# Transformer block: gated linear attention, softmax attention, cross-attention and MLP

A Trainium2 kernel in Tile, and a series of changes to it. Each change is traced through the code, then its result is given.

The kernel runs one block on 512 tokens: gated linear attention (`Gla`) and biased softmax attention (`Pair`) write the eight `mix` tiles, then come the output projection, cross-attention and the MLP. Most large projections use fp16 high and low halves, three matmuls per k tile (high by high and the two cross products), accumulated in the three `pg` and five `ps` PSUM banks. The tensor engine keeps program order through `manual_schedule`; the other engines' ready work may be reordered, and semaphores are generated from tile accesses. Projections are generators queued in `fill`, and `fill(n)` places n of their steps between the parts of the attention code. Weights pass through five `wst` and ten `whl` slots, staged a few entries ahead by `W.get`.

## The inputs

The reference program's inputs, by name, type and shape:

~~~text
x: float32 [1, 512, 1024]
mem: float32 [1, 256, 1024]
rp_table: float32 [32, 8]
norm_mix: float32 [1, 1024]
w_in: float32 [1, 1024, 3088]
w_gate_up: float32 [1, 16, 256]
b_gate: float32 [1, 256]
g_norm: float32 [1, 128]
w_out: float32 [1, 1024, 1024]
norm_xattn: float32 [1, 1024]
norm_mem: float32 [1, 1024]
w_xq: float32 [1, 1024, 1024]
w_xkv: float32 [1, 1024, 2048]
w_xo: float32 [1, 1024, 1024]
norm_mlp: float32 [1, 1024]
w_up: float32 [1, 1024, 4096]
w_down: float32 [1, 4096, 1024]
norm_final: float32 [1024]
~~~

## The kernel

This version passes the check below. Parts that the changes do not touch are left out, as marked.

~~~python
import math
from contextlib import ExitStack
import concourse.bass as bass
import concourse.tile as tile
from concourse import mybir
from concourse.masks import make_identity
from concourse._compat import with_exitstack
F16 = mybir.dt.float16
F32 = mybir.dt.float32
I32 = mybir.dt.int32
AF = mybir.ActivationFunctionType
ALU = mybir.AluOpType
AX = mybir.AxisListType
P = 128
T = 512
M = 256
KT = 8
EPS = 1e-6
NEG = -1e30
SW = 64.0
SA = 16.0
SP = 4096.0
SH = 1.0 / 16
NDIST = 384
LOOK = 3
LOOK_MLP = 5
LOOK_MEM = 6
UP = (
# ... lines 29 to 35 left out
):
    nc = tc.nc
    PE, ACT, DVE, POOL = nc.tensor, nc.scalar, nc.vector, nc.gpsimd
    PSUM = bass.MemoryType.PSUM
    ctx.enter_context(tc.manual_schedule(engines={mybir.EngineType.PE}))
    ACT.preload_act_table_set("natural_log_exp_and_others")
    pc = ctx.enter_context(tc.tile_pool(name="pc", bufs=1))
    pw = ctx.enter_context(tc.tile_pool(name="pw", bufs=1))
    pa = ctx.enter_context(tc.tile_pool(name="pa", bufs=8))
    pst = ctx.enter_context(tc.tile_pool(name="pst", bufs=2))
    psum = ctx.enter_context(tc.tile_pool(name="psum", bufs=1, space=PSUM))
    pdr = ctx.enter_context(tc.tile_pool(name="pdr", bufs=1, space=bass.MemoryType.DRAM))
    def bank(tag, bufs, name):
        return psum.tile([P, 512], F32, tag=tag, bufs=bufs, name=name)
    def gbank(name):
        return bank("pg", 3, name)
    def sbank(name):
        return bank("ps", 5, name)
    csb = pc.tile([P, 352], F32, name="csb")
    mks = [csb[:, 32 * i:32 * i + 32] for i in range(3)]
    wgu = csb[:, 96:352]
    gsb = pc.tile([P, 48], F32, name="gsb")
    nc.sync.dma_start(gsb, gains)
    ones = pc.tile([P, P], F32, name="ones")
    POOL.memset(ones, 1.0)
    ident = pc.tile([P, P], F32, name="ident")
    make_identity(nc, ident)
    one_c = ones[:, 0:1]
    eps_c = pc.tile([P, 1], F32, name="eps_c")
    POOL.memset(eps_c, EPS)
    gneg = pc.tile([P, 48], F32, name="gneg")
    DVE.tensor_scalar(gneg, gsb, -0.5, None, op0=ALU.mult)
    G_MIX, G_X, G_MEM, G_MLP, G_FIN, G_BG, G_GN = 0, 8, 16, 24, 32, 40, 42
    class Weights:
        def __init__(self):
            self.order = []
            self.done = 0
            self.tiles = {}
        def add(self, key, src, width=1024):
            self.order.append((key, src, width))
        def stage(self, width=1024):
            return pw.tile([P, width], F32, tag="wst", bufs=5, name=f"wst{self.done}")
        def load(self, src, width=1024):
            stg = self.stage(width)
            nc.sync.dma_start(stg, src)
            return stg
        def pieces(self, n):
# ... lines 83 to 85 left out
            wt = pw.tile([P, 2, width], F16, tag="whl", bufs=10, name=f"whl{self.done}")
# ... lines 87 to 95 left out
        def ahead(self, upto):
            while self.done < min(upto, len(self.order)):
                key, src, _ = self.order[self.done]
                if key[0] == "mem":
                    self.done += 1
                    src(self.load)
                    continue
                for _ in self.pieces(1):
                    pass
        def get(self, key, look=LOOK):
            pos = next(i for i, o in enumerate(self.order) if o[0] == key) if key not in self.tiles else self.tiles[key][0]
            self.ahead(pos + 1 + look)
            return self.tiles[key][1]
        def add_unit(self, m, j):
            a = {}
            def plain(r, c):
                def f():
                    a[r, c] = self.load(w_down[4 * (m + 4 * (r - 1)) + j + 2 * (c - 1)])
                    return a[r, c]
                return f
            def s3():
                a[2, 1] = plain(2, 1)()
                DVE.tensor_tensor(a[1, 1], a[1, 1], a[2, 1], op=ALU.subtract)
                return a[1, 1]
            def s1():
                a[2, 2] = plain(2, 2)()
                DVE.tensor_tensor(a[2, 1], a[2, 1], a[2, 2], op=ALU.add)
                return a[2, 1]
            def s2():
                DVE.tensor_tensor(a[1, 1], a[2, 2], a[1, 1], op=ALU.subtract)
                return a[1, 1]
            def s4():
                DVE.tensor_tensor(a[1, 2], a[1, 2], a[1, 1], op=ALU.subtract)
                return a[1, 2]
# ... lines 130 to 134 left out
            def plain():
                a["x"] = self.load(w_up[f])
                return a["x"]
            def s3():
                a["y"] = self.load(w_up[f + 16])
                DVE.tensor_tensor(a["x"][:, x1], a["x"][:, x1], a["y"][:, x1], op=ALU.subtract)
                return a["x"][:, x1]
            def s1():
                DVE.tensor_tensor(a["y"][:, x1], a["y"][:, x1], a["y"][:, x2], op=ALU.add)
                return a["y"]
            def s24():
                DVE.tensor_tensor(a["x"][:, x1], a["y"][:, x2], a["x"][:, x1], op=ALU.subtract)
                DVE.tensor_tensor(a["x"][:, x2], a["x"][:, x2], a["x"][:, x1], op=ALU.subtract)
                return a["x"]
# ... lines 149 to 156 left out
    W = Weights()
# ... lines 158 to 181 left out
    for j in range(2):
# ... lines 183 to 188 left out
        for m in range(4):
            W.add_unit(m, j)
    def gemm_steps(ps, key, act, c0=0, c1=T, kts=range(8), start=True, stop=True, base=0, look=LOOK, **kw):
        wt = W.get(key, look).rearrange("p s (k c) -> p s k c", k=8)
        kts = list(kts)
        for i, kt in enumerate(kts):
            a = act[base + kt]
            st, sp = start and i == 0, stop and i == len(kts) - 1
            PE.matmul(ps, wt[:, 0, kt, :], a[:, 0, c0:c1], start=st, stop=False, **kw)
            PE.matmul(ps, wt[:, 0, kt, :], a[:, 1, c0:c1], start=False, stop=False, **kw)
            PE.matmul(ps, wt[:, 1, kt, :], a[:, 0, c0:c1], start=False, stop=sp, **kw)
            yield
    def gemm(*a, **k):
        for _ in gemm_steps(*a, **k):
            pass
    def gemm_tok_steps(ps, keys, act, t0, look=LOOK):
        ws = [W.get(k, look).rearrange("p s (k c) -> p s k c", k=2) for k in keys]
        for kt in range(8):
            w = ws[kt // 2]
            a = act[kt]
            st, sp = kt == 0, kt == 7
            PE.matmul(ps, a[:, 0, t0:t0 + P], w[:, 0, kt % 2, :], start=st, stop=False)
            PE.matmul(ps, a[:, 0, t0:t0 + P], w[:, 1, kt % 2, :], start=False, stop=False)
            PE.matmul(ps, a[:, 1, t0:t0 + P], w[:, 0, kt % 2, :], start=False, stop=sp)
            yield
    class Fill:
        def __init__(self):
            self.q = []
        def add(self, *gens):
            self.q.extend(gens)
# ... lines 219 to 225 left out
        def until(self, left):
            while len(self.q) > left:
                self(1)
        def drain(self):
            self(1 << 30)
    fill = Fill()
    def split(dst_h, dst_l, src, scale):
        ACT.activation(dst_h, src, AF.Copy, scale=scale)
        DVE.scalar_tensor_tensor(dst_l, src, scale, dst_h, op0=ALU.mult, op1=ALU.subtract)
    def rstd_neg2(ssq, n, dim, nm, out=None):
        y = pst.tile([P, 512], F32, tag="ny", bufs=1, name=f"y{nm}")[:, :n]
        w = pst.tile([P, 512], F32, tag="nw", bufs=2, name=f"w{nm}")[:, :n]
        ACT.activation(w, ssq, AF.Ln, scale=1.0 / dim)
        ACT.activation(y, w, AF.Exp, scale=-0.5)
        ACT.activation(w, y, AF.Square)
        DVE.scalar_tensor_tensor(w, ssq, 1.0 / dim, w, op0=ALU.mult, op1=ALU.mult)
        o = w if out is None else out
        DVE.scalar_tensor_tensor(o, w, 3.0, y, op0=ALU.subtract, op1=ALU.mult)
        return o
    rstds = {}
    def norm_steps(xs, n, gcol, dst, c0, ssq, nm, inplace=False, keep=None):
        w = rstds[nm] = rstd_neg2(ssq, n, 1024, nm)
        for kt in range(8):
            y = xs[kt] if inplace else keep[kt] if keep else pst.tile([P, 256], F32, tag="yn", bufs=4, name=f"yn{nm}_{kt}")
# ... lines 250 to 252 left out
    def norm_split(*a, **k):
        for _ in norm_steps(*a, **k):
            pass
    class SumSq:
        def __init__(self, acc, name):
            self.acc, self.n, self.name, self.i = acc, acc.shape[1], name, 0
        def add(self, src, eng=None):
            def square(dst):
                if eng is None:
                    ACT.activation(dst, src, AF.Square)
                else:
                    eng.tensor_tensor(dst, src, src, op=ALU.mult)
            if self.i == 0:
                square(self.acc)
            else:
                sq = pst.tile([P, 512], F32, tag="sq", bufs=2, name=f"sq{self.name}_{self.i}")[:, :self.n]
                square(sq)
                E = POOL if self.name[0] == "f" else DVE
                if self.i == 1:
                    E.tensor_scalar(self.acc, self.acc, 1024 * EPS / P, None, op0=ALU.add)
                E.tensor_tensor(self.acc, self.acc, sq, op=ALU.add)
            self.i += 1
        def total(self, last=None, between=None):
            ps = sbank(f"ssq{self.name}")[:, :self.n]
            PE.matmul(ps, ones, self.acc, start=True, stop=last is None)
            if last is not None:
                if between is not None:
                    between()
                sq = pst.tile([P, 512], F32, tag="sq", bufs=2, name=f"sq{self.name}_l")[:, :self.n]
# ... lines 282 to 284 left out
    def sums(name, *parts):
        acc = pst.tile([P, 512], F32, tag="acc", bufs=1, name=f"acc{name}")
        return [SumSq(acc[:, a:b], f"{name}{a}") for a, b in parts]
    HALVES = ((0, T // 2), (T // 2, T))
    sx = ExitStack()
    px = sx.enter_context(tc.tile_pool(name="px", bufs=1, side="right"))
    kx = [px.tile([P, 2, M], F16, name=f"kx{n}") for n in range(8)]
    vx = [px.tile([P, 2, 1024], F16, name=f"vx{n}") for n in range(2)]
    sm = ExitStack()
    pm = sm.enter_context(tc.tile_pool(name="pm", bufs=1, side="right"))
    mixf = [pm.tile([P, T], F32, name=f"mix{n}") for n in range(8)]
    mix = [m.bitcast(F16).rearrange("p (s t) -> p s t", s=2) for m in mixf]
    s1 = ExitStack()
    p1 = s1.enter_context(tc.tile_pool(name="p1", bufs=1))
    SX = 4.0
    IX = -0.5 / (SW * SX)
    act0 = [pa.tile([P, 2, T], F16, tag="act", name=f"act0_{k}") for k in range(8)]
    wx = p1.tile([P, T], F32, name="wx")
    wxt = pc.tile([P, 4], F32, name="wxt")
    gx = pc.tile([P, 8], F32, name="gx")
    DVE.tensor_scalar(gx, gsb[:, G_MIX:G_MIX + 8], SX, None, op0=ALU.mult)
    s2 = ExitStack()
    pg = s2.enter_context(tc.tile_pool(name="pgla", bufs=1, reuse_waits="tile"))
    def tmp(nm):
        return p1.tile([P, T], F32, tag="yx", bufs=3, name=nm)
# ... lines 310 to 315 left out
    xf = [p1.tile([P, T], F32, tag="qk" if k < 6 else "va", bufs=6 if k < 6 else 4, name=f"xf{k}") for k in range(8)]
    accs = [pst.tile([P, 512], F32, tag=t, bufs=n, name=f"accx{i}") for i, (t, n) in enumerate((("acc", 1), ("nw", 2)))]
    gps = [(sbank if i < 3 else gbank)(f"g{i}") for i in range(4)]
    for j in range(4):
        for i, _ in enumerate(W.pieces(2)):
            k = 2 * j + i
            nc.sync.dma_start(xf[k], x_t[:, k, :])
            ACT.activation(act0[k][:, 0, :], xf[k], AF.Copy, scale=gx[:, k:k + 1])
            DVE.scalar_tensor_tensor(act0[k][:, 1, :], xf[k], gx[:, k:k + 1], act0[k][:, 0, :], op0=ALU.mult, op1=ALU.subtract)
            acc = accs[k // 4]
            sq = acc if k % 4 == 0 else pst.tile([P, 512], F32, tag="sq", bufs=2, name=f"sqx{k}")
            ACT.activation(sq, xf[k], AF.Square)
            if k == 0:
                POOL.tensor_scalar(acc, acc, 1024 * EPS / P, None, op0=ALU.add)
            elif k % 4:
                DVE.tensor_tensor(acc, acc, sq, op=ALU.add)
    nc.sync.dma_start(csb, consts)
    for j in range(4):
        w = W.tiles["gqk", j][1].rearrange("p s (k n c) -> p s k n c", k=2, n=4)
        for i in range(2):
            x = act0[2 * j + i]
            for n, ps in enumerate(gps):
                for a, b in ((0, 0), (0, 1), (1, 0)):
                    PE.matmul(ps, w[:, a, i, n, :], x[:, b, :], start=(j == 0 and i == 0 and a == 0 and b == 0),
                              stop=(j == 3 and i == 1 and a == 1), skip_group_check=True)
            if (j, i) == (3, 0):
                tot = sbank("ssx")
                for m, acc in enumerate(accs):
                    PE.matmul(tot, ones, acc, start=m == 0, stop=m == 1)
                rstd_neg2(tot, T, 1024, "x", wx)
    W.ahead(7)
    def evict(dst, ps, scale):
        DVE.scalar_tensor_tensor(dst, ps, scale * IX, wx, op0=ALU.mult, op1=ALU.mult)
    for n, ps in enumerate(gps):
        t = (gq, gk)[n % 2][n // 2] = pg.tile([P, T], F32, name=f"gqk{n}")
        evict(t, ps, (0.125, 1.0)[n % 2])
    IS = 1.0 / (SW * SA)
    rmask = tmp("rmask")
    POOL.memset(rmask, 1.0)
    POOL.memset(rmask.rearrange("p (n t) -> p n t", t=P)[:, :, 0:1], 0.0)
    psg = gbank("glr")
    wg = W.get("glr").rearrange("p s (k c) -> p s k c", k=8)
    for i in range(2):
        for a, b in ((0, 0), (0, 1), (1, 0)):
            for j in range(4):
                kt = 2 * j + i
                PE.matmul(psg[32 * j:32 * j + 32, :], wg[:, a, kt, :], act0[kt][:, b, :],
                          start=(i == 0 and a == 0 and b == 0), stop=(i == 1 and a == 1),
                          tile_position=(0, 32 * j), skip_group_check=True)
    glr = pg.tile([P, T], F32, tag="gz", bufs=5, name="glr")
    evict(glr, psg, 1.0)
    def v3(t, s):
        return t.rearrange("p (n t) -> p n t", t=s)
    def vg_steps(t):
        ps = gbank(f"vg{t}")
        yield from gemm_tok_steps(ps, [("vg", j) for j in range(4)], act0, t * P, 5)
        vg[t] = pg.tile([P, 512], F32, name=f"vgs{t}")
        ACT.activation(vg[t], ps, AF.Copy, scale=wxt[:, t:t + 1])
    def va_steps(t):
        ps = gbank(f"va{t}")
        yield from gemm_tok_steps(ps, [("va", j) for j in range(4)], act0, t * P)
        va[t] = p1.tile([P, 2, 512], F16, tag="va", bufs=4, name=f"vas{t}")
        split(va[t][:, 0, :], va[t][:, 1, :], ps, wxt[:, t:t + 1])
    aq, ak = {}, {}
    def qk_steps(p):
        for lst, col, sc in ((aq, 0, 0.125), (ak, 4, 1.0)):
            ps = gbank(f"qk{col + p}")
            yield from gemm_steps(ps, ("tt", col + p), act0)
            nm = f"qks{col + p}"
            lst[p] = p1.tile([P, 2, T], F16, tag="qk", bufs=6, name=nm) if p < 3 else pt.tile([P, 2, T], F16, name=nm)
            y = tmp(f"qkf{col + p}")
            evict(y, ps, SA * sc)
            split(lst[p][:, 0, :], lst[p][:, 1, :], y, 1.0)
    SM = 4.0
    EM = -0.5 * SA / (SW * SM)
    actm = [mix[k // 2][:, k % 2, :].rearrange("p (s t) -> p s t", s=2) for k in range(8)]
    gmem = pc.tile([P, 8], F32, name="gmem")
    DVE.tensor_scalar(gmem, gsb[:, G_MEM:G_MEM + 8], SM, None, op0=ALU.mult)
    wmt = pc.tile([P, 2], F32, name="wmt")
    wm = pg.tile([P, M], F32, name="wm")
    accm = pst.tile([P, 512], F32, tag="acc", bufs=1, name="accm")
    def mem_half(j):
        def f(load):
# ... lines 399 to 403 left out
            for i in range(2):
# ... lines 405 to 408 left out
                else:
                    sq = pst.tile([P, 512], F32, tag="sq", bufs=2, name=f"sqm{j}{i}")
# ... lines 411 to 414 left out
    def memsum_steps():
        psm = sbank("ssm")[:, :M]
        PE.matmul(psm, ones, accm[:, :M], start=True, stop=False)
        PE.matmul(psm, ones, accm[:, M:], start=False, stop=True)
        rstd_neg2(psm, M, 1024, "m", wm)
        yield
# ... lines 421 to 426 left out
    def xk_steps(n):
        ps = gbank(f"xk{n}")[:, :M]
        for i, _ in enumerate(gemm_steps(ps, ("xk", n), actm, c1=M, look=LOOK_MEM)):
            if i % 2:
                yield
        kf = pst.tile([P, M], F32, tag="yn", bufs=4, name=f"kf{n}")
        DVE.scalar_tensor_tensor(kf, ps, EM, wm, op0=ALU.mult, op1=ALU.mult)
        split(kx[n][:, 0, :], kx[n][:, 1, :], kf, 1.0)
    def xv_steps(c, t):
        ps = gbank(f"xv{c}{t}")
        yield from gemm_tok_steps(ps, [("xv", 4 * c + j) for j in range(4)], actm, t * P, LOOK_MEM)
        cs = slice(c * 512, c * 512 + 512)
        split(vx[t][:, 0, cs], vx[t][:, 1, cs], ps, wmt[:, t:t + 1])
    def rg_steps(h):
        ps = gbank(f"rg{h}")
        yield from gemm_steps(ps, ("tt", 8 + h), act0)
        x = tmp(f"rgx{h}")
        e, u = (pst.tile([P, 512], F32, tag=t, bufs=2, name=f"rg{t}{h}") for t in ("sq", "nw"))
        evict(x, ps, 1.0)
        ACT.activation(e, x, AF.Exp, scale=-1.0)
        DVE.tensor_scalar(e, e, 1e30, None, op0=ALU.min)
# ... lines 448 to 450 left out
        DVE.scalar_tensor_tensor(u, e, 2.0, u, op0=ALU.subtract, op1=ALU.mult)
        DVE.scalar_tensor_tensor(x, x, -1.0, u, op0=ALU.mult, op1=ALU.mult)
        DVE.tensor_tensor(x, x, mixf[4 + h], op=ALU.mult)
        split(mix[4 + h][:, 0, :], mix[4 + h][:, 1, :], x, 1.0)
    class Gla:
        def zl(self, nm):
            return pg.tile([P, T], F32, tag="gz", bufs=5, name=f"{nm}_{self.pr}")
        def __init__(self, pr):
            self.pr = pr
            bg = gsb[:, G_BG + pr:G_BG + pr + 1]
            psz = sbank(f"z{pr}")
            PE.matmul(psz, wgu[:, pr * P:pr * P + P], glr, start=True, stop=True)
            g = self.g = pg.tile([P, T], F32, tag="gg", bufs=1, name=f"g{pr}")
            DVE.tensor_scalar(g, psz, bg, 0.0, op0=ALU.add, op1=ALU.min)
            e = pg.tile([P, T], F32, tag="ge", bufs=1, name=f"e{pr}")
            ACT.activation(e, psz, AF.Abs, bias=bg)
            ACT.activation(e, e, AF.Exp, scale=-1.0)
            ACT.activation(e, e, AF.Ln, bias=one_c)
            DVE.tensor_tensor(g, g, e, op=ALU.subtract)
            b = self.b = pg.tile([P, T], F32, tag="gb", bufs=2, name=f"b{pr}")
            DVE.tensor_tensor_scan(b, rmask, g, 0.0, op0=ALU.mult, op1=ALU.add)
            DVE.tensor_scalar(e, g, -320.0, None, op0=ALU.max)
            DVE.tensor_tensor_scan(g, rmask, e, 0.0, op0=ALU.mult, op1=ALU.add)
        def dref(self, src, s, ref, nm):
            d = pg.tile([P, T], F32, tag="gd", bufs=2, name=f"{nm}_{self.pr}")
            n = T // s
            DVE.tensor_tensor(v3(d, s), v3(src, s), v3(src, s)[:, :, ref:ref + 1].to_broadcast([P, n, s]), op=ALU.subtract)
            return d
        def prep_fine(self):
            q, k = gq[self.pr], gk[self.pr]
            d = self.dref(self.g, 8, 3, "dF")
            qF, kF = self.zl("qF"), self.zl("kF")
            ACT.activation(qF, d, AF.Exp, scale=1.0 / 16)
            ACT.activation(kF, d, AF.Exp, scale=-1.0 / 16)
            DVE.tensor_tensor(qF, qF, q, op=ALU.mult)
            DVE.tensor_tensor(kF, kF, k, op=ALU.mult)
            return kF, qF
        def prep_level(self, s):
            q, k = gq[self.pr], gk[self.pr]
            d = self.dref(self.b, 2 * s, s - 1, f"d{s}")
            dv, qv, kv = v3(d, 2 * s), v3(q, 2 * s), v3(k, 2 * s)
            if s <= 16:
                qz, kz = self.zl(f"qz{s}"), self.zl(f"kz{s}")
                POOL.memset(v3(qz, 2 * s)[:, :, :s], 0.0)
                POOL.memset(v3(kz, 2 * s)[:, :, s:], 0.0)
            else:
                qz = kz = self.zl(f"z{s}")
            qzv, kzv = v3(qz, 2 * s), v3(kz, 2 * s)
            ACT.activation(qzv[:, :, s:], dv[:, :, s:], AF.Exp, scale=1.0 / 16)
            ACT.activation(kzv[:, :, :s], dv[:, :, :s], AF.Exp, scale=-1.0 / 16)
            DVE.tensor_tensor(qzv[:, :, s:], qzv[:, :, s:], qv[:, :, s:], op=ALU.mult)
            DVE.tensor_tensor(kzv[:, :, :s], kzv[:, :, :s], kv[:, :, :s], op=ALU.mult)
            return kz, qz
        def banks(self):
            self.psl = [sbank(f"psL{self.pr}{hh}") for hh in range(2)]
        def small(self, off, kq):
            kk, qq = kq
            for J in range(4):
                for m in range(4):
                    for hh in range(2):
                        r, c = slice(64 * hh, 64 * hh + 64), J * P + 32 * m
                        PE.matmul(self.psl[hh][32 * m:32 * m + 32, off + J * 32:off + J * 32 + 32], kk[r, c:c + 32],
                                  qq[r, c:c + 32], start=True, stop=True,
                                  tile_position=(64 * hh, 32 * m), skip_group_check=True)
        def mid(self, z):
            for J in range(4):
                for m in range(2):
                    for hh in range(2):
                        r, c, o = slice(64 * hh, 64 * hh + 64), J * P + 64 * m, 384 + J * 32
                        PE.matmul(self.psl[hh][64 * m:64 * m + 32, o:o + 32], z[r, c:c + 32],
                                  z[r, c + 32:c + 64], start=True, stop=True,
                                  tile_position=(64 * hh, 64 * m), skip_group_check=True)
        def large(self, z):
            ps64 = sbank(f"ps64_{self.pr}")
            for J in range(4):
                for hh in range(2):
                    r, c = slice(64 * hh, 64 * hh + 64), J * P
                    PE.matmul(ps64[r, J * 64:J * 64 + 64], z[r, c:c + 64], z[r, c + 64:c + 128],
                              start=True, stop=True, tile_position=(64 * hh, 64 * hh), skip_group_check=True)
            adg = self.adg = pg.tile([P, 8, P], F32, tag="adg", bufs=1, name=f"adg{self.pr}")
            POOL.memset(adg, 0.0)
            ac = pg.tile([P, 8, 32], F32, tag="ac", bufs=1, name=f"ac{self.pr}")
            for hh in range(2):
                a4 = ac[:, 4 * hh:4 * hh + 4, :]
                d4 = adg[:, 4 * hh:4 * hh + 4, :]
                mb = [mk.unsqueeze(1).to_broadcast([P, 4, 32]) for mk in (mks[0], mks[1].bitcast(I32), mks[2].bitcast(I32))]
                p4 = [self.psl[hh][:, o:o + P].rearrange("p (n t) -> p n t", t=32) for o in (0, 128, 256, 384)]
                DVE.tensor_tensor(a4, p4[0], mb[0], op=ALU.mult)
                DVE.copy_predicated(a4, mb[1], p4[1])
                DVE.copy_predicated(a4, mb[2], p4[2])
                for m in range(2):
                    r = slice(64 * m, 64 * m + 32)
                    ACT.copy(d4[r, :, 64 * m + 32:64 * m + 64], p4[3][r, :, :])
                ACT.copy(d4[0:64, :, 64:128], ps64[64 * hh:64 * hh + 64, 0:256].rearrange("p (n t) -> p n t", t=64))
            for m in range(4):
                r = slice(32 * m, 32 * m + 32)
                DVE.tensor_copy(adg[r, :, r], ac[r, :, :])
        def prep_cross(self):
            q, k, b = gq[self.pr], gk[self.pr], self.b
            kc = self.kc = self.zl("kc")
            d = self.dref(b, P, P - 1, "dc")
            ACT.activation(kc[:, :384], d[:, :384], AF.Exp, scale=-1.0 / 16)
            DVE.tensor_tensor(kc[:, :384], kc[:, :384], k[:, :384], op=ALU.mult)
            et = self.et = pg.tile([P, 4], F32, tag="et", bufs=1, name=f"et{self.pr}")
            ACT.activation(et, v3(b, P)[:, :, P - 1], AF.Exp, scale=1.0 / 16)
            qb = self.qb = self.zl("qb")
            ACT.activation(qb[:, :384], b[:, 128:512], AF.Exp, scale=1.0 / 16)
            DVE.tensor_tensor(qb[:, :384], qb[:, :384], q[:, 128:512], op=ALU.mult)
        def keys(self):
            ps = sbank(f"kT{self.pr}")
            for J in range(3):
                PE.transpose(ps[:, J * P:J * P + P], self.kc[:, J * P:J * P + P], ident)
            self.kT = pg.tile([P, 384], F32, tag="kT", bufs=1, name=f"kT{self.pr}")
            ACT.copy(self.kT, ps[:, 0:384])
        def states(self):
            ps = sbank(f"st{self.pr}")
            for J in range(3):
                for hh in range(2):
                    h = 2 * self.pr + hh
                    PE.matmul(ps[64 * hh:64 * hh + 64, J * P:J * P + P], self.kT[:, J * P + 64 * hh:J * P + 64 * hh + 64],
                              vg[J][:, h * P:h * P + P], start=True, stop=True,
                              tile_position=(0, 64 * hh), skip_group_check=True)
            st = self.st = pg.tile([P, 384], F32, tag="st", bufs=1, name=f"st{self.pr}")
            ACT.copy(st[:, 0:P], ps[:, 0:P])
            for J in (1, 2):
                c = slice(J * P, J * P + P)
                DVE.scalar_tensor_tensor(st[:, c], st[:, J * P - P:J * P], self.et[:, J:J + 1], ps[:, c], op0=ALU.mult, op1=ALU.add)
        def outp(self):
            self.po = [sbank(f"go{2 * self.pr + hh}") for hh in range(2)]
            for hh in range(2):
                h = 2 * self.pr + hh
                for J in range(4):
                    PE.matmul(self.po[hh][:, J * P:J * P + P], vg[J][:, h * P:h * P + P], self.adg[:, hh * 4 + J, :],
                              start=J == 0, stop=False, skip_group_check=True)
            for J in range(1, 4):
                for hh in range(2):
                    r = slice(64 * hh, 64 * hh + 64)
                    PE.matmul(self.po[hh][:, J * P:J * P + P], self.st[r, J * P - P:J * P], self.qb[r, J * P - P:J * P],
                              start=False, stop=J == 3, skip_group_check=True)
            self.sq = []
            for hh in range(2):
                sq = pg.tile([P, T], F32, tag="gd", bufs=2, name=f"gsq{2 * self.pr + hh}")
                ACT.activation(sq, self.po[hh], AF.Square)
                self.sq.append(sq)
        def norm(self, hh):
            h = 2 * self.pr + hh
            pv = sbank(f"gss{h}")
            PE.matmul(pv, ones, self.sq[hh], start=True, stop=True)
            v = pg.tile([P, T], F32, tag="gd", bufs=2, name=f"gv{h}")
            ACT.activation(v, pv, AF.Identity, bias=eps_c, scale=1.0 / (P * SA * SA))
            w = rstd_neg2(v, T, 1.0, f"g{h}")
            DVE.scalar_tensor_tensor(mixf[4 + h], self.po[hh], gneg[:, G_GN:G_GN + 1], w, op0=ALU.mult, op1=ALU.mult)
    bscr = pdr.tile([8, P, T], F32, name="bscr")
    def table():
        oh = tmp("oh")[0:33, :NDIST]
        nc.sync.dma_start(oh, onehot)
        rpt = pc.tile([33, 8], F32, name="rpt")
        POOL.memset(rpt, 1.0)
        nc.sync.dma_start(rpt[0:32, :], rp)
        psb = sbank("bv")
        PE.matmul(psb[0:8, 0:NDIST], rpt, oh, start=True, stop=True)
        bvec = tmp("bvec")[0:8, :NDIST]
        DVE.tensor_copy(bvec, psb[0:8, 0:NDIST])
        bscr1 = pdr.tile([8, NDIST], F32, name="bscr1")
        nc.gpsimd.dma_start(bscr1, bvec)
        nc.gpsimd.dma_start(
            bass.AP(tensor=bscr.tensor, offset=bscr.offset, ap=[[P * T, 8], [T + 1, P], [1, NDIST]]),
            bass.AP(tensor=bscr1.tensor, offset=bscr1.offset, ap=[[NDIST, 8], [0, P], [1, NDIST]]),
        )
    bias = {}
    def load_bias(p):
        bias[p] = []
        for hh in range(2):
            h = 2 * p + hh
            bq = (pt if p % 2 else p1).tile([P, T], F32, tag="bq", bufs=2, name=f"bq{h}")
            nc.sync.dma_start(bq[:, 256:], bscr[h, :, 127:383])
            POOL.tensor_copy(bq[:, :256], bq[:, 256:257].to_broadcast([P, 256]))
            bias[p].append(bq)
    fill.add(*[vg_steps(t) for t in range(4)], qk_steps(0), qk_steps(1), memsum_steps())
    fill.add(xk_steps(0), xk_steps(1), memrow_steps(), *[xk_steps(n) for n in range(2, 8)])
    fill.add(*[xv_steps(c, t) for c in range(2) for t in range(2)])
    fill(7)
    gl = [Gla(0), Gla(1)]
    pw_ = sbank("wxt")
    for t in range(4):
        PE.transpose(pw_[:, t * P:t * P + P], wx[:, t * P:t * P + P], ident)
    DVE.tensor_scalar(wxt, pw_.rearrange("p (n t) -> p n t", t=P)[:, :, 0], SA * IX, None, op0=ALU.mult)
    for pr in range(2):
        G = gl[pr]
        f, z8 = G.prep_fine(), G.prep_level(8)
        fill(24 if pr == 0 else 8)
        G.banks()
        G.small(0, f)
        z16 = G.prep_level(16)
        fill(4)
        G.small(128, z8)
        z32 = G.prep_level(32)
        fill(4)
        G.small(256, z16)
        z64 = G.prep_level(64)
        fill(6)
        G.mid(z32[0])
        G.prep_cross()
        fill(6)
        G.large(z64[0])
        if pr == 0:
            table()
        fill(6)
        G.keys()
        fill(6)
        G.states()
        if pr == 1:
            load_bias(0)
        fill(6)
        G.outp()
        fill(6)
        for hh in range(2):
            G.norm(hh)
            fill(4)
# ... lines 670 to 674 left out
    pt = s3.enter_context(tc.tile_pool(name="patt", bufs=1, reuse_waits="tile"))
    class Pair:
        def __init__(self, p):
            self.p, self.pr = p, {}
            self.bq = bias.pop(p)
            self.sm = pt.tile([P, 3, 4, 2], F32, tag="sm4", bufs=2, name=f"sm4_{p}")
        def score(self, qt):
            p = self.p
            n = P * (qt + 1)
            pss = [sbank(f"s{p}_{qt}_{hh}")[:, :n] for hh in range(2)]
            qs = slice(qt * P, qt * P + P)
            for i, (a, b) in enumerate(((0, 0), (0, 1), (1, 0))):
                for hh, ps in enumerate(pss):
                    r = slice(64 * hh, 64 * hh + 64)
                    PE.matmul(ps, aq[p][r, a, qs], ak[p][r, b, :n], start=i == 0, stop=i == 2)
            mx, ng, sm = (self.sm[:, i, qt, :] for i in range(3))
            for hh, ps in enumerate(pss):
                s = self.pr[qt, hh] = pt.tile([P, n], F32, tag=f"p{qt}", bufs=2, name=f"p{p}_{qt}_{hh}")
# ... lines 693 to 703 left out
        def parts(self, qt):
            if qt == 3:
                self.pq = [pt.tile([P, 2, 10, P], F16, tag="pq", bufs=3, name=f"pq{self.p}_{hh}") for hh in range(2)]
# ... lines 707 to 716 left out
        def trans(self):
            self.ph = []
            for hh in range(2):
                pT = pt.tile([P, 20, P], F16, tag="pT", bufs=3, name=f"pT{self.p}_{hh}")
                nc.sync.dma_start(pT, self.pq[hh].rearrange("p s n t -> p (s n t)"), transpose=True)
                self.ph.append(pT.rearrange("p (s n) t -> p s (n t)", s=2))
    def attn_out(pair):
        p = pair.p
        ps = sbank(f"o{p}")
        offs = (0, 512, 1024, 896)
        for kt in range(4):
            n = T - P * kt
            for a, b in ((0, 0), (0, 1), (1, 0)):
                for hh in range(2):
                    h = 2 * p + hh
                    PE.matmul(ps[64 * hh:64 * hh + 64, P * kt:T], va[kt][:, a, 64 * h:64 * h + 64],
                              pair.ph[hh][:, b, offs[kt]:offs[kt] + n],
                              start=(kt == 0 and a == 0 and b == 0), stop=(kt == 3 and a == 1),
                              tile_position=(0, 64 * hh), skip_group_check=True)
        split(mix[p][:, 0, :], mix[p][:, 1, :], ps, 1.0 / SP)
    NPRE = 4
    early = {}
    def early_steps():
        for kts in ((0, 1, 4, 5), (6,), (7,)):
            for n in range(NPRE):
                if n not in early:
                    early[n] = sbank(f"out{n}")
                yield from gemm_steps(early[n], ("out", n), mix, 0, T, kts, start=kts[0] == 0, stop=False, skip_group_check=True)
    def residual_steps(nm, act, hf, ssq):
        c0 = hf * HT
        ns = range(8)
        if nm == "out":
            ns = range(NPRE, 8)
            if hf == 0:
                for n in range(NPRE):
                    yield from gemm_steps(early[n], (nm, n), act, 0, T, (2, 3), start=False, skip_group_check=True)
                    DVE.scalar_tensor_tensor(xr[n], early[n], IS, xr[n], op0=ALU.mult, op1=ALU.add)
                    for i in range(2):
                        ssq[i].add(xr[n][:, i * HT:i * HT + HT])
        for n in ns:
            ps = gbank(f"{nm}{n}_{hf}")[:, :HT]
            yield from gemm_steps(ps, (nm, n), act, c0, c0 + HT)
            xs = xr[n][:, c0:c0 + HT]
            DVE.scalar_tensor_tensor(xs, ps, IS, xs, op0=ALU.mult, op1=ALU.add)
            ssq[hf].add(xs)
    xr = [None] * 8
    def load_xr():
        for k in range(8):
            xr[k] = pa.tile([P, T], F32, tag="act", name=f"xr{k}")
            nc.sync.dma_start(xr[k], x_t[:, k, :])
    HT = T // 2
    ssq = sums("out", *HALVES)
    fill.add(qk_steps(2), *[va_steps(t) for t in range(4)], qk_steps(3), *[rg_steps(h) for h in (1, 2, 3)])
    pairs = {}
    for i in range(5):
        if i < 4:
            pairs[i] = Pair(i)
            if i < 3:
                load_bias(i + 1)
        if i in (2, 3):
            fill.until({2: 4, 3: 3}[i])
        if i == 4:
            fill.drain()
            load_xr()
            fill.add(early_steps(), residual_steps("out", mix, 0, ssq))
        for g in range(4):
            if i < 4:
                pairs[i].score(3 - g)
                fill(8 if (i, g) == (0, 0) else (5, 6, 5, 3)[i])
            elif g > 0:
                fill(4)
        if 1 <= i < 4:
            if i == 1:
                fill.until(4)
            fill((0, 4, 0, 4)[i])
            attn_out(pairs.pop(i - 1))
        if i < 4:
            pairs[i].trans()
            fill((4, 0, 0, 0)[i])
    fill(6)
    attn_out(pairs.pop(3))
    s3.close()
    s1.close()
    pb = ctx.enter_context(tc.tile_pool(name="pb", bufs=8, reuse_waits="tile"))
    def new_act(nm):
        return [pb.tile([P, 2, T], F16, tag="act2", name=f"{nm}{k}") for k in range(8)]
    def normed(nm, hf, ssq, gcol, dst, keep=None):
        c0 = hf * HT
        norm_split([xr[k][:, c0:c0 + HT] for k in range(8)], HT, gcol, dst, c0, ssq, f"{nm}{hf}", keep=keep)
    s4 = ExitStack()
    pq = s4.enter_context(tc.tile_pool(name="pq", bufs=8, reuse_waits="tile"))
    act2 = new_act("act2_")
    fill.drain()
    fill.add(residual_steps("out", mix, 1, ssq))
    fill(7)
    tot = ssq[0].total()
# ... lines 813 to 815 left out
    qx = [pq.tile([P, 2, T], F16, tag="qx", name=f"qx{n}") for n in range(8)]
    ox = [pq.tile([P, 2, T], F16, tag="ox", name=f"ox{n}") for n in range(8)]
    def xq_steps(hf):
        c0 = hf * HT
        for n in range(8):
            ps = gbank(f"xq{n}_{hf}")[:, :HT]
            yield from gemm_steps(ps, ("xq", n), act2, c0, c0 + HT)
            split(qx[n][:, 0, c0:c0 + HT], qx[n][:, 1, c0:c0 + HT], ps, 1.0 / (16.0 * SW))
    class XHead:
        def __init__(self, h, hf):
            self.h, self.c0, self.nm = h, hf * HT, f"{h}_{hf}"
        def score(self):
# ... lines 828 to 837 left out
            sm = pq.tile([P, 6], F32, tag="xsm", bufs=3, name=f"xsm{nm}")
            DVE.tensor_reduce(sm[:, 0:2], ps.rearrange("p (n t) -> p n t", t=M), axis=AX.X, op=ALU.max)
            DVE.tensor_scalar(sm[:, 2:4], sm[:, 0:2], -1.0 / (SA * SA), None, op0=ALU.mult)
            pr = pq.tile([P, 2, M], F32, tag="xp", bufs=3, name=f"xp{nm}")
# ... lines 842 to 846 left out
            xq = pq.tile([P, 2, 2, 2, P], F16, tag="xpq", bufs=2, name=f"xpq{nm}")
# ... lines 848 to 851 left out
            pT = pq.tile([P, 8, P], F16, tag="xpT", bufs=3, name=f"xpT{nm}")
            nc.sync.dma_start(pT, xq.rearrange("p s m q t -> p (s m q t)"), transpose=True)
            self.pT = pT.rearrange("p (s n) t -> p s (n t)", s=2)
        def outp(self):
            h, c0 = self.h, self.c0
            ps = sbank(f"xo{self.nm}")
            for dt in range(2):
                o = ps[:, dt * HT:dt * HT + HT]
                dc = slice((2 * h + dt) * P, (2 * h + dt) * P + P)
                for mt in range(2):
                    ms = slice(mt * HT, mt * HT + HT)
                    PE.matmul(o, vx[mt][:, 0, dc], self.pT[:, 0, ms], start=(mt == 0), stop=False)
                    PE.matmul(o, vx[mt][:, 0, dc], self.pT[:, 1, ms], start=False, stop=False)
                    PE.matmul(o, vx[mt][:, 1, dc], self.pT[:, 0, ms], start=False, stop=(mt == 1))
            for dt in range(2):
                split(ox[2 * h + dt][:, 0, c0:c0 + HT], ox[2 * h + dt][:, 1, c0:c0 + HT],
                      ps[:, dt * HT:dt * HT + HT], 1.0 / SP)
    def xattn(hf):
        hs = [XHead(h, hf) for h in range(4)]
        for i in range(6):
            if i < 4:
                hs[i].score()
                fill(4)
            if 1 <= i <= 4:
                fill(4)
            if i == 5:
                fill(6)
            if i >= 2:
                hs[i - 2].outp()
                fill(4)
    fill.add(xq_steps(0))
    fill(13)
    tot = ssq[1].total()
# ... lines 885 to 901 left out
    ph = ctx.enter_context(tc.tile_pool(name="ph", bufs=1, reuse_waits="tile"))
    hs, right = {}, {}
    def up_steps(f, c0, c1, last=True):
# ... lines 905 to 907 left out
        r = ph.tile([P, T], F32, tag="hr", bufs=2, name=f"hr{f}_{c0}")[:, :n]
        if f not in hs:
            hs[f] = ph.tile([P, T], F32, tag="hs", bufs=4, name=f"hs{f}")
# ... lines 911 to 918 left out
    def combine(x, y):
        for o, u, v in ((x[:, :HT], x[:, HT:], x[:, :HT]), (x[:, HT:], y[:, HT:], x[:, HT:]),
                        (y[:, HT:], y[:, HT:], x[:, :HT]), (y[:, :HT], y[:, :HT], y[:, HT:])):
            DVE.tensor_tensor(o, u, v, op=ALU.subtract)
    def quarters(f):
        x, y = hs[f], hs[f + 16]
        b11 = ph.tile([P, 2, HT], F16, tag="b11", bufs=8, name=f"b11_{f}")
        b2, t13, t42 = (ph.tile([P, 2, T], F16, tag=t, bufs=8, name=f"{t}_{f}") for t in ("b2", "t13", "t42"))
# ... lines 927 to 934 left out
    ynorm = {k: ph.tile([P, T], F32, tag="yu", bufs=10, name=f"ynorm{k}") for k in (0, 4, 1, 5, 2, 6, 3, 7)}
    rup = {}
    def rup_steps():
        for k in range(4):
# ... lines 939 to 945 left out
            t13, t42 = (ph.tile([P, 2, T], F16, tag="yu", bufs=10, name=f"{t}_{k}") for t in ("u13", "u42"))
# ... lines 947 to 952 left out
    IU = IS * SH ** 0.5
    def pair_steps(f, order):
        hs[f], hs[f + 16] = (ph.tile([P, T], F32, tag="hs", bufs=4, name=f"hs{g}") for g in (f, f + 16))
# ... lines 956 to 1008 left out
    def chain(*gens):
        for g in gens:
            yield from g
# ... lines 1012 to 1018 left out
    ID = 1.0 / (SW * SH)
    parts = ((0, HT), (HT, HT + 128), (HT + 128, T))
    ssf = sums("f", *parts)
    def product(ps, m, j, p, kts, start, c=slice(0, HT)):
        w = W.get(("p", m, j, p), LOOK_MLP).rearrange("p s (k c) -> p s k c", k=8)
        for kt in kts:
# ... lines 1025 to 1030 left out
    class Unit:
        def __init__(self, m, j):
            self.m, self.j, self.nm = m, j, f"{m}{j}"
            self.banks = {}
        def part(self, c):
            if c not in self.banks:
                self.banks[c] = (gbank if c == "b" else sbank)(f"{c}{self.nm}")[:, :HT]
            return self.banks[c]
        def keep(self, ps, nm):
            v = ph.tile([P, HT], F32, tag="v" + nm, bufs=2, name=f"v{nm}{self.nm}")
            ACT.activation(v, ps, AF.Copy, scale=ID)
            return v
# ... lines 1043 to 1072 left out
    NF = 2
# ... lines 1074 to 1100 left out
    def scaled(i):
        a, b = parts[i]
        n = 512 // (b - a)
        ys = [pb.tile([P, n, b - a], F32, tag="act2", name=f"yf{k}_{i}") for k in range(0, 8, n)]
# ... lines 1105 to 1142 left out
    def last(o, ps):
        DVE.scalar_tensor_tensor(o, ps, ID, o, op0=ALU.mult, op1=ALU.add)
        return o
# ... lines 1146 to 1159 left out
    def tiles(w):
        k, n = w.shape
        u = w.reshape(k // 1024, 8, 128, n // 128, 128).transpose(3, 0, 2, 1, 4)
        return f(u.reshape(-1, 128, 1024))
    def wides(w):
        k, n = w.shape
        u = w.reshape(4, 2, 128, n // 512, 512).transpose(3, 0, 2, 1, 4)
        return f(u.reshape(-1, 128, 1024))
    def cols(v):
        return v.reshape(-1, 128).T
# ... lines 1170 to 1210 left out
def kernel(**inputs):
# ... lines 1212 to 1218 left out
    for name, a in laid.items():
        arrays[f"in_{name}"] = a
        args.append(nc.dram_tensor(f"in_{name}", a.shape, mybir.dt.from_np(a.dtype), kind="ExternalInput").ap())
    args.append(nc.dram_tensor("out_t", (128, 8, 512), F32, kind="ExternalOutput").ap())
# ... lines 1223 to 1228 left out
~~~

## The check

Each version is built for the chip and then run in the instruction-level simulator with its race detector on. The run must end, and the outputs must be finite and agree with the reference within bounds. A version can fail by a data race (a PSUM bank conflict among them), a semaphore race, a deadlock, NaN or inf, wrong values, a read of memory that it has not written, or a refusal by the build. The simulator fills memory that was never written with NaN and refuses most reads of bytes that still belong to an earlier tile. Tile gives a tile its slot at its first write; tiles of one tag take their slots in the order in which the code first writes them, while other ready work may be reordered; a deadlock over slots is found when the kernel is built.

## Change 1, to the kernel above

~~~diff
--- before.py
+++ after.py
@@ -602,7 +602,7 @@
             DVE.scalar_tensor_tensor(mixf[4 + h], self.po[hh], gneg[:, G_GN:G_GN + 1], w, op0=ALU.mult, op1=ALU.mult)
     bscr = pdr.tile([8, P, T], F32, name="bscr")
     def table():
-        oh = tmp("oh")[0:33, :NDIST]
+        oh = pst.tile([P, 512], F32, tag="acc", bufs=1, name="oh")[0:33, :NDIST]
         nc.sync.dma_start(oh, onehot)
         rpt = pc.tile([33, 8], F32, name="rpt")
         POOL.memset(rpt, 1.0)
~~~

The change takes `oh` in `table()` from the single `acc` slot of `pst` instead of the `yx` ring of `tmp`. Two things are to be checked: whether the uses of `accm` up to `memsum_steps` and those of `oh` up to the `psb` matmul follow one another without a cycle in PE order, and whether the `yx` ring serves `rmask`, `bvec` and the `qkf` tiles with `oh` gone.

`accm` takes the one `acc` slot at its first write in `mem_half`, which `W.ahead` runs on reaching a `mem` entry. `memsum_steps` reads both halves of `accm` and calls no `W` method, so the two entries are staged by gets in front of it. The last such get is ("tt", 5) in `qk_steps(1)`, reaching `LOOK = 3` entries further. The get of ("tt", 1), one key earlier, reaches two entries past ("tt", 5), which includes the first `mem` entry.

Four `vg_steps` of 8 steps and two `qk_steps` of 16 put `memsum_steps` behind 64 steps. `table()` comes after 7+24+4+4+6+6 = 51, three steps into ("tt", 1). So `accm` owns the slot, and the PE, in program order, has the `psb` matmul ahead of the matmuls on `accm`.

The circle closes: the DMA into `oh` waits for `acc`; `accm` leaves it after the `memsum_steps` matmuls; those stand behind the `psb` matmul; that matmul waits for `oh`. The `yx` ring merely loses a user; the `acc` slot never passes from `accm` to `oh`.

Verdict: it deadlocks.

Result: the version deadlocked.

~~~text
DeadlockException: Deadlock detected!
Tile adg1_1543 (needed by I-1544, InstMemset from kernel.py::531) is waiting for a slot of tag 'adg' of pool 'pgla' (bufs=1); all of that tag's slots are held by adg0_847.
Tile oh_866 (needed by I-867, InstDMACopy from kernel.py::606) is waiting for a slot of tag 'acc' of pool 'pst' (bufs=1); all of that tag's slots are held by accm_404.
Tile xr0_2615 (needed by I-2616, InstDMACopy from kernel.py::766) is waiting for a slot of tag 'act' of pool 'pa' (bufs=8); all of that tag's slots are held by act0_0_116, act0_1_117, act0_2_118, act0_3_119, act0_4_120, act0_5_121, act0_6_122, act0_7_123.
Tile et1_1508 (needed by I-1509, InstActivation from kernel.py::555) is waiting for a slot of tag 'et' of pool 'pgla' (bufs=1); all of that tag's slots are held by et0_793.
[cut]
~~~

## Change 2, to the kernel above

~~~diff
--- before.py
+++ after.py
@@ -600,23 +600,22 @@
             ACT.activation(v, pv, AF.Identity, bias=eps_c, scale=1.0 / (P * SA * SA))
             w = rstd_neg2(v, T, 1.0, f"g{h}")
             DVE.scalar_tensor_tensor(mixf[4 + h], self.po[hh], gneg[:, G_GN:G_GN + 1], w, op0=ALU.mult, op1=ALU.mult)
+    oh = pst.tile([P, 512], F32, tag="acc", bufs=1, name="oh")[0:33, :NDIST]
+    nc.sync.dma_start(oh, onehot)
+    rpt = pc.tile([33, 8], F32, name="rpt")
+    POOL.memset(rpt, 1.0)
+    nc.sync.dma_start(rpt[0:32, :], rp)
+    psb = sbank("bv")
+    PE.matmul(psb[0:8, 0:NDIST], rpt, oh, start=True, stop=True)
+    bvec = pst.tile([P, 512], F32, tag="sq", bufs=2, name="bvec")[0:8, :NDIST]
+    DVE.tensor_copy(bvec, psb[0:8, 0:NDIST])
+    bscr1 = pdr.tile([8, NDIST], F32, name="bscr1")
+    nc.gpsimd.dma_start(bscr1, bvec)
     bscr = pdr.tile([8, P, T], F32, name="bscr")
-    def table():
-        oh = tmp("oh")[0:33, :NDIST]
-        nc.sync.dma_start(oh, onehot)
-        rpt = pc.tile([33, 8], F32, name="rpt")
-        POOL.memset(rpt, 1.0)
-        nc.sync.dma_start(rpt[0:32, :], rp)
-        psb = sbank("bv")
-        PE.matmul(psb[0:8, 0:NDIST], rpt, oh, start=True, stop=True)
-        bvec = tmp("bvec")[0:8, :NDIST]
-        DVE.tensor_copy(bvec, psb[0:8, 0:NDIST])
-        bscr1 = pdr.tile([8, NDIST], F32, name="bscr1")
-        nc.gpsimd.dma_start(bscr1, bvec)
-        nc.gpsimd.dma_start(
-            bass.AP(tensor=bscr.tensor, offset=bscr.offset, ap=[[P * T, 8], [T + 1, P], [1, NDIST]]),
-            bass.AP(tensor=bscr1.tensor, offset=bscr1.offset, ap=[[NDIST, 8], [0, P], [1, NDIST]]),
-        )
+    nc.gpsimd.dma_start(
+        bass.AP(tensor=bscr.tensor, offset=bscr.offset, ap=[[P * T, 8], [T + 1, P], [1, NDIST]]),
+        bass.AP(tensor=bscr1.tensor, offset=bscr1.offset, ap=[[NDIST, 8], [0, P], [1, NDIST]]),
+    )
     bias = {}
     def load_bias(p):
         bias[p] = []
@@ -636,6 +635,8 @@
         PE.transpose(pw_[:, t * P:t * P + P], wx[:, t * P:t * P + P], ident)
     DVE.tensor_scalar(wxt, pw_.rearrange("p (n t) -> p n t", t=P)[:, :, 0], SA * IX, None, op0=ALU.mult)
     for pr in range(2):
+        if pr == 1:
+            load_bias(0)
         G = gl[pr]
         f, z8 = G.prep_fine(), G.prep_level(8)
         fill(24 if pr == 0 else 8)
@@ -653,8 +654,6 @@
         G.prep_cross()
         fill(6)
         G.large(z64[0])
-        if pr == 0:
-            table()
         fill(6)
         G.keys()
         fill(6)
~~~

The change inlines `table()` ahead of the fills, puts `oh` and `bvec` in the `acc` and `sq` slots, and adds a `load_bias(0)` at the start of the second pass. Two things are to be checked: whether `oh` gets and frees the `acc` slot without a cycle with `accx0` or `accm`, and whether two `load_bias(0)` calls fit the two `bq` slots and leave `Pair(0)` complete tiles.

The last `W` call above the inlined block is `W.get("glr")`, and `accm = pst.tile(...)` stands below that call. The generators that stage further entries start in `fill(7)`, below the block. Tag `acc` is therefore first written by `accx0`, then `oh`, then `accm`. `accx0` is last read by `PE.matmul(tot, ones, acc, ...)`, ahead of the `psb` matmul on the PE; `oh` is read only by the `psb` matmul; `accm` is read in `memsum_steps`, later still. Each release needs only PE work ahead of the next owner's. `psb` is the fifth `ps` bank after `g0` to `g2` and `ssx`, and `bvec` is freed by its DMA to `bscr1`.

Each `load_bias(0)` takes two `bq` tiles from `p1`, since `p % 2` is 0. The second call resets `bias[p] = []`, so the first pair is touched only by its DMA and `POOL.tensor_copy`, and both slots come back without PE work. `Pair(0)` pops the second pair: columns 256 to 511 come from `bscr`, columns 0 to 255 from the copy. Both tiles are complete.

Verdict: it passes the check.

Result: the version passed the check.

## Change 3, on top of change 2

~~~diff
--- before.py
+++ after.py
@@ -658,8 +658,6 @@
         G.keys()
         fill(6)
         G.states()
-        if pr == 1:
-            load_bias(0)
         fill(6)
         G.outp()
         fill(6)
~~~

The change removes the `load_bias(0)` call after `G.states()`, leaving the one at the start of the second pass. Two things are to be checked: whether the remaining call reads `bscr` only after the `nc.gpsimd.dma_start` that fills it has landed, and whether the two `bq` tiles in `bias[0]` keep their contents from that call until `Pair(0)` has used them.

The fill of `bscr` is issued on the GpSimd queue, the `bq` loads on the Sync queue. The Trainium skill's page "DMA: Bandwidth & Descriptors" says that only a wait on the first DMA's completion semaphore orders two DMAs. Both sides name the same tile: the fill through `tensor=bscr.tensor, offset=bscr.offset`, the load through `bscr[h, :, 127:383]`. The fill is traced before `fill(7)` and the load in the second pass, so the load is a recorded read after write and waits for that semaphore. The fill writes row p at columns p to p+383; columns 127 to 382 lie inside that range for every p from 0 to 127.

The remaining call runs once, at `pr == 1`, and takes both `bq` slots of `p1`. `load_bias(1)` takes its tiles from `pt`, another pool. The next `bq` tiles of `p1` come from `load_bias(2)`, traced at `i == 1`, after the four `pairs[0].score` calls. Their DMA waits until every access of the earlier two is done, and no score of `Pair(0)` waits for them. `bias.pop(0)` therefore hands over two intact tiles.

Verdict: it passes the check.

Result: the version passed the check.

## Change 4, to the kernel above

~~~diff
--- before.py
+++ after.py
@@ -659,7 +659,9 @@
         G.keys()
         fill(6)
         G.states()
-        if pr == 1:
+        if pr == 0:
+            f, z8 = gl[1].prep_fine(), gl[1].prep_level(8)
+        else:
             load_bias(0)
         fill(6)
         G.outp()
@@ -737,11 +739,16 @@
     NPRE = 4
     early = {}
     def early_steps():
-        for kts in ((0, 1, 4, 5), (6,), (7,)):
-            for n in range(NPRE):
-                if n not in early:
-                    early[n] = sbank(f"out{n}")
-                yield from gemm_steps(early[n], ("out", n), mix, 0, T, kts, start=kts[0] == 0, stop=False, skip_group_check=True)
+        for n in range(NPRE):
+            early[n] = sbank(f"out{n}")
+            yield from gemm_steps(early[n], ("out", n), mix, 0, T, (0, 1, 4, 5), stop=False, skip_group_check=True)
+        for n in range(NPRE):
+            yield from gemm_steps(early[n], ("out", n), mix, 0, T, (6,), start=False, stop=False, skip_group_check=True)
+        for n in (NPRE, NPRE + 1):
+            early[n] = gbank(f"out{n}_0")[:, :HT]
+            yield from gemm_steps(early[n], ("out", n), mix, 0, HT, (0, 1, 4, 5, 6), stop=False, skip_group_check=True)
+        for n in range(NPRE):
+            yield from gemm_steps(early[n], ("out", n), mix, 0, T, (7,), start=False, stop=False, skip_group_check=True)
     def residual_steps(nm, act, hf, ssq):
         c0 = hf * HT
         ns = range(8)
~~~

The change prepares `gl[1]`'s fine and level-8 tiles during the first pass as well, and makes `early_steps` also accumulate two half-width `gbank` groups. Two things are to be checked: whether the five `gz` slots serve both preparations of `gl[1]` beside `qb`, and whether `residual_steps` still forms complete sums for outputs 4 and 5 within the `pg` banks and `whl` slots.

By `G.states()` of the first pass, every `gz` tile but `qb` has had its last matmul issued: `small` read the fine, 8 and 16 tiles, `mid` read `z32`, `large` read `z64`, and `keys` read `kc`. That leaves four of five slots for the added `qF`, `kF`, `qz8` and `kz8`. No matmul reads these four, because the second pass rebinds `f` and `z8`, so their slots return after the DVE multiplies. The second pass's own four tiles take them. Its `prep_level(16)` uses the slot of `qb`, freed by `outp`, and one freed by `small(0, f)`. No release needs PE work behind its waiter.

`early[4]` and `early[5]` sum k tiles 0, 1, 4, 5, 6 in two of three `pg` banks and have no reader. `residual_steps` runs `range(NPRE, 8)` in fresh banks over all eight k tiles, so outputs 4 and 5 are complete; the two unread banks are free after their last matmul. Outputs 0 to 3 still receive 0, 1, 4, 5, then 6, 7, then 2, 3. Six `out` weights and three of lookahead make nine of ten `whl` slots.

Verdict: it passes the check.

Result: the version passed the check.

## Change 5, to the kernel above

~~~diff
--- before.py
+++ after.py
@@ -560,7 +560,7 @@
             ps = sbank(f"kT{self.pr}")
             for J in range(3):
                 PE.transpose(ps[:, J * P:J * P + P], self.kc[:, J * P:J * P + P], ident)
-            self.kT = pg.tile([P, 384], F32, tag="kT", bufs=1, name=f"kT{self.pr}")
+            self.kT = pg.tile([P, T], F32, tag="ge", bufs=1, name=f"kT{self.pr}")[:, :384]
             ACT.copy(self.kT, ps[:, 0:384])
         def states(self):
             ps = sbank(f"st{self.pr}")
@@ -637,7 +637,9 @@
     DVE.tensor_scalar(wxt, pw_.rearrange("p (n t) -> p n t", t=P)[:, :, 0], SA * IX, None, op0=ALU.mult)
     for pr in range(2):
         G = gl[pr]
-        f, z8 = G.prep_fine(), G.prep_level(8)
+        if pr == 0:
+            f, z8 = G.prep_fine(), G.prep_level(8)
+        z16 = G.prep_level(16)
         fill(24 if pr == 0 else 8)
         G.banks()
         G.small(0, f)
~~~

The change puts `kT` in the `ge` slot, runs `prep_fine` and `prep_level(8)` only when `pr == 0`, and adds an earlier `prep_level(16)`. Two things are to be checked: whether the five `gz` slots serve the tiles live around both `prep_level(16)` calls, and whether the `f` and `z8` that `small` reads in each pass come from that pass's `Gla`.

On the first pass `prep_fine` and `prep_level(8)` fill four of the five `gz` slots with `qF`, `kF`, `qz8` and `kz8`; the slot of `glr` is freed by the `psz` matmuls. The second pass does not rebind `f` and `z8`, so its `G.small(0, f)` and `G.small(128, z8)` read the same four tiles, which stay held until then. One slot is left.

The added `prep_level(16)` passes through it: no matmul reads its tiles, so `qz` and then `kz` free the slot after their DVE multiplies. The second call's `qz` takes it for `G.small(256, z16)`, and its `kz` finds five slots held. The memset of `kz` waits for a slot; `qz` is released after `small(256, z16)`, which also reads `kz`; the other four are released by the second pass's `small` calls, behind `small(256, z16)` in PE order. Nothing frees a slot.

A second fault is that the second pass would score with tiles of `gl[0]`, giving wrong values. The build meets the deadlock first, before any value exists.

Verdict: it deadlocks.

Result: the version deadlocked.

~~~text
DeadlockException: Deadlock detected!
Tile adg1_1545 (needed by I-1546, InstMemset from kernel.py::531) is waiting for a slot of tag 'adg' of pool 'pgla' (bufs=1); all of that tag's slots are held by adg0_857.
Tile xr0_2617 (needed by I-2618, InstDMACopy from kernel.py::768) is waiting for a slot of tag 'act' of pool 'pa' (bufs=8); all of that tag's slots are held by act0_0_116, act0_1_117, act0_2_118, act0_3_119, act0_4_120, act0_5_121, act0_6_122, act0_7_123.
Tile et1_1510 (needed by I-1511, InstActivation from kernel.py::555) is waiting for a slot of tag 'et' of pool 'pgla' (bufs=1); all of that tag's slots are held by et0_803.
Tile kz16_0_646 (needed by I-648, InstMemset from kernel.py::495) is waiting for a slot of tag 'gz' of pool 'pgla' (bufs=5); all of that tag's slots are held by kF_0_503, kz8_0_511, qF_0_502, qz16_0_645, qz8_0_510.
[cut]
~~~
